# A change to a kernel

A Trainium2 kernel in raw Bass. Each change is traced through the code before it is run; then its result is given, and at the end why.

## The inputs

From the reference program:

~~~python
D_MODEL = 2048
BATCH = 1
SEQ = 256
DEPTH = 1
MEM_LEN = 256
GRID_W = 64
N_MIXERS = 4
GROUP_W = D_MODEL // N_MIXERS
ML_HEADS = 4
ML_DH = GROUP_W // ML_HEADS
ML_CHUNK = 64
ML_CONV = 3
HG_HEADS = 4
HG_DK = GROUP_W // HG_HEADS
HG_CHUNK = 16
FN_GROUPS = 4
FN_CH = GROUP_W // FN_GROUPS
NA_HEADS = 8
NA_DH = GROUP_W // NA_HEADS
NA_KH = 8
NA_KW = 16
XA_HEADS = 4
XA_DH = D_MODEL // XA_HEADS
MOE_GROUPS = 4
MOE_PER_GROUP = 8
MOE_EXPERTS = MOE_GROUPS * MOE_PER_GROUP
MOE_TOPK = 2
MOE_FF = D_MODEL // 4
MOE_BLOCK = 128
EPS = 1e-6
F32 = jnp.float32
IN_SIZES = (GROUP_W, GROUP_W, GROUP_W, GROUP_W, 4 * ML_HEADS,
            GROUP_W, GROUP_W, GROUP_W, GROUP_W, GROUP_W,
            GROUP_W,
            GROUP_W, GROUP_W, GROUP_W)
IN_W = 13 * GROUP_W + 4 * ML_HEADS
kernel_name = 'hybrid_parallel_heads_hmoe_encoder'
_drawn_inputs = setup_inputs
def setup_inputs(seed: int = 0) -> dict:
    key = jax.random.key(seed)
    ks = jax.random.split(key, 24)
    nrm = lambda k, shape, scale: jax.random.normal(k, shape, F32) * scale
    gain = lambda k, shape: 1.0 + 0.02 * jax.random.normal(k, shape, F32)
    gate_base = jnp.tile(jnp.concatenate([jnp.zeros((ML_HEADS,), F32), jnp.linspace(3.0, 6.0, ML_HEADS, dtype=F32)]), 2)
    dsc = D_MODEL ** -0.5
    return {
        'x': nrm(ks[0], (BATCH, SEQ, D_MODEL), 1.0),
        'mem': nrm(ks[1], (BATCH, MEM_LEN, D_MODEL), 1.0),
        'norm_mix': gain(ks[2], (DEPTH, D_MODEL)),
        'norm_cross': gain(ks[3], (DEPTH, D_MODEL)),
        'norm_ffn': gain(ks[4], (DEPTH, D_MODEL)),
        'norm_final': gain(ks[5], (D_MODEL,)),
        'norm_mem': gain(ks[6], (D_MODEL,)),
        'w_in': nrm(ks[7], (DEPTH, D_MODEL, IN_W), dsc),
        'mlstm_conv': nrm(ks[8], (DEPTH, ML_CONV, 2 * GROUP_W), ML_CONV ** -0.5),
        'mlstm_gate_bias': gate_base[None, :] + nrm(ks[9], (DEPTH, 4 * ML_HEADS), 0.1),
        'hgrn_lower_bound': nrm(ks[10], (DEPTH, GROUP_W), 0.1),
        'na_rpb': nrm(ks[11], (DEPTH, NA_HEADS, 2 * NA_KH - 1, 2 * NA_KW - 1), 0.05),
        'group_gain': gain(ks[12], (DEPTH, D_MODEL)),
        'w_out': nrm(ks[13], (DEPTH, D_MODEL, D_MODEL), dsc),
        'xa_wq': nrm(ks[14], (DEPTH, D_MODEL, D_MODEL), dsc),
        'xa_wk': nrm(ks[15], (DEPTH, D_MODEL, D_MODEL), dsc),
        'xa_wv': nrm(ks[16], (DEPTH, D_MODEL, D_MODEL), dsc),
        'xa_wo': nrm(ks[17], (DEPTH, D_MODEL, D_MODEL), dsc),
        'moe_router_group': nrm(ks[18], (DEPTH, D_MODEL, MOE_GROUPS), dsc),
        'moe_router_expert': nrm(ks[19], (DEPTH, D_MODEL, MOE_EXPERTS), dsc),
        'moe_w1': nrm(ks[20], (DEPTH, MOE_EXPERTS, D_MODEL, MOE_FF), dsc),
        'moe_w3': nrm(ks[21], (DEPTH, MOE_EXPERTS, D_MODEL, MOE_FF), dsc),
        'moe_w2': nrm(ks[22], (DEPTH, MOE_EXPERTS, MOE_FF, D_MODEL), MOE_FF ** -0.5),
    }
def setup_inputs(seed=0):
    import zlib
    import numpy as np
    out = dict(_drawn_inputs(seed))
    spreads = {}
    factors = {'norm_cross': 8.0, 'norm_final': 7.543, 'norm_mem': 8.0, 'na_rpb': 2.695, 'norm_ffn': 8.0}
    for name, (base, spread) in spreads.items():
        noise = np.random.default_rng([zlib.crc32(name.encode()), seed]).standard_normal(out[name].shape)
        drawn = base * np.exp(spread * noise) if base else spread * noise
        out[name] = jnp.asarray(drawn.astype(out[name].dtype))
    for name, factor in factors.items():
        out[name] = (out[name] * factor).astype(out[name].dtype)
    return out
~~~

## The kernel

This version passes the check below. Parts that the changes do not touch are left out, as marked.

~~~python
from contextlib import ExitStack
import numpy as np
import concourse.bass as bass
from concourse import mybir
ALU = mybir.AluOpType
ACT = mybir.ActivationFunctionType
AX = mybir.AxisListType
F32 = mybir.dt.float32
I32 = mybir.dt.int32
U32 = mybir.dt.uint32
U8 = mybir.dt.uint8
F32R = mybir.dt.float32r
P = 128
D = 2048
KT = D // P
T = 256
NT = T // P
GW = 512
NH = 4
CH = 4
NCH = KT // CH
RING_A = 4
# ... lines 23 to 42 left out
W_IN = [
# ... lines 44 to 49 left out
G_IN = len(W_IN)
G_WK, G_WV, G_WO, G_WQ, G_XO = G_IN, G_IN + 4, G_IN + 8, G_IN + 12, G_IN + 16
HG_LEVELS = 8
HG_LEAD = 3
G_ML = 7
NA_CHUNKS = [(3,), (4, 5), (6, 7), (8, 9), (10, 11), (12, 13), (14,), (15,)]
# ... lines 56 to 82 left out
    before = (c[:, None] < c[None, :]) * 1.0
# ... lines 84 to 101 left out
def flat(v):
    if len(v.shape) == 3:
        return v.rearrange("p a b -> p (a b)")
    return v.rearrange("p a b c -> p (a b c)")
# ... lines 106 to 109 left out
def program(nc, ins, out, dbg=None):
    dbg = dbg or {}
    with ExitStack() as ctx:
# ... lines 113 to 117 left out
        arena = Arena(sb("arena", [P, 202 * 256]))
        def at_r(name, kib, shape):
            return nc.alloc_sbuf_tensor_at(name, shape, F32R, offset=base + int(kib * 1024))
        ident = sb("ident", [P, P])
        cols = sb("cols", [P, 104])
        table = sb("table", [1, 128], I32)
        diag = sb("diag", [P, NT, P])
# ... lines 125 to 128 left out
        ps = ctx.enter_context(nc.psum_tensor("ps", [P, 8, 512], F32))
        h = arena(0, NT, D)
        ring_a = [arena(16 + 8 * i, CH, 512) for i in range(RING_A)]
# ... lines 132 to 145 stand in the diff
        buf["q"], buf["k"] = arena(128, NH, T), arena(132, NH, T)
        buf["mv"] = arena(136, NT, NH, P + 1)
        o = 140.25
        for n in ("mo", "hq", "hff", "hfb", "hi", "hg", "fu", "nq", "nk", "nv"):
# ... lines 150 to 178 left out
        yml = arena(124, NT, GW)
        fa = arena(112, NT, NH, 2, P)
# ... lines 181 to 187 stand in the diff
        qT = arena(80, KT, T)
        xp = [arena(128 + 2 * i, NT, T) for i in range(XA_H)]
# ... lines 190 to 202 left out
        before, ones, iota, iotap = (routec[:, 0:P], routec[:, P:2 * P], routec[:, 2 * P:2 * P + SLOTS],
                                     routec[:, 2 * P + SLOTS:])
# ... lines 205 to 233 left out
        S = {}
# ... lines 235 to 249 left out
        s_ring = [sem(f"ring_a{i}") for i in range(RING_A)]
        s_up = [[sem(f"ring_up{m}_{i}") for i in range(ECH)] for m in range(2)]
        s_dn = [sem(f"ring_dn{i}") for i in range(ECH)]
        block = ctx.enter_context(nc.Block())
# ... lines 254 to 260 stand in the diff
            else:
                base = G_IN + 4 * ((g - G_IN) // 4)
                w, c0 = ins[w_src[base]][0], 512 * (g - base)
            return w[i * CH * P:(i + 1) * CH * P, c0:c0 + 512].rearrange("(c p) n -> p c n", p=P)
# ... lines 265 to 271 left out
        def _(sp):
            for j in range(NT):
                sp.dma_start(x0[:, j, :], ins["x"][0, j * P:(j + 1) * P, :]).then_inc(S["x_half0" if j == 0 else "x_half1"], 16)
            sp.dma_start(ident[:], ins["c_eye"]).then_inc(S["eye_in"], 16)
            for n, name in enumerate(["norm_mix", "norm_cross", "norm_ffn", "norm_mem", "group_gain"]):
                src = ins[name] if name == "norm_mem" else ins[name][0]
                sp.dma_start(rows[n * KT:(n + 1) * KT, :], src.rearrange("(k p) -> k p", p=P)).then_inc(S["rows_in"], 16)
            sp.dma_start(rows[80:104, :], ins["mlstm_conv"][0].rearrange("t (c p) -> (t c) p", p=P)).then_inc(S["rows_in"], 16)
            sp.dma_start(ffn_gain[:], ins["norm_ffn"][0].rearrange("(p k) -> p k", k=KT)).then_inc(S["ffn_in"], 16)
            def load_dense(g):
                for i in range(NCH):
                    c = g * NCH + i
                    if c >= RING_A:
                        sp.wait_ge(S["chunk_used"], c - RING_A + 1)
                    sp.dma_start(ring_a[i], dense_chunk(g, i)).then_inc(s_ring[i], 16)
            for g in range(4):
                load_dense(g)
                if g == 0:
                    with nc.allow_non_contiguous_dma(reason="gate columns"):
                        sp.dma_start(wg, ins["w_in"][0][:, G_COL:G_COL + 16].rearrange("(c p) n -> p c n", p=P)).then_inc(S["wg_in"], 16)
                        sp.dma_start(gbias, ins["mlstm_gate_bias"][0].rearrange("(k h) -> h k", h=NH)).then_inc(S["gbias_in"], 16)
                    sp.dma_start(mem, ins["mem"][0].rearrange("(j p) d -> p j d", p=P)).then_inc(S["mem_in"], 16)
                    sp.dma_start(mixc, ins["c_mix"]).then_inc(S["cmix_in"], 16)
                    sp.dma_start(arena(188.25, 5 * 256), ins["c_dft"]).then_inc(S["cdft_in"], 16)
                    sp.dma_start(hmask_f, ins["c_masks"]).then_inc(S["cmask_in"], 16)
            for g in range(4, G_WO):
                load_dense(g)
            def load_up(e, n, m, i):
                if not (isinstance(n, int) and n == 0):
                    sp.wait_ge(S["up_used0" if m == 0 else "up_used1"], n * ECH + (i + 1 - ECH))
                sp.dma_start(ring_up[m][i], up_chunk(e, m, i)).then_inc(s_up[m][i], 16)
            def load_down(e, n, i):
                if not (isinstance(n, int) and n == 0):
                    sp.wait_ge(S["dn_used"], n * ECH + (i + 1 - ECH))
                sp.dma_start(ring_dn[i], down_chunk(e, i)).then_inc(s_dn[i], 16)
            def load_expert(e, n):
                for m in range(2):
                    for i in range(ECH):
# ... lines 310 to 318 stand in the diff
                sp.dma_start(wr[:, :, 0:NG], ins["moe_router_group"][0].rearrange("(c p) n -> p c n", p=P)).then_inc(S["wr_in"], 16)
                sp.dma_start(wr[:, :, NG:], ins["moe_router_expert"][0].rearrange("(c p) n -> p c n", p=P)).then_inc(S["wr_in"], 16)
            sp.dma_start(routec, ins["c_route"]).then_inc(S["route_in"], 16)
# ... lines 322 to 324 left out
            sp.wait_ge(S["chunk_used"], (G_XO + 4) * NCH)
# ... lines 326 to 329 left out
            sp.wait_ge(S["tab_dve"], 3)
# ... lines 331 to 335 left out
            sp.wait_ge(S["c_tp"], 1)
            sp.dma_start(fgain, ins["norm_final"].rearrange("(a d) -> a d", a=1).to_broadcast([P, D])).then_inc(S["fgain_in"], 16)
            for j in range(NT):
                sp.wait_ge(S["fin_dve"], j + 1)
                sp.dma_start(out[0, j * P:(j + 1) * P, :], res[:, j, :]).then_inc(S["out_done"], 16)
            sp.wait_ge(S["out_done"], 16 * NT)
        @block.gpsimd
        def _(pool):
            nc.gpsimd.memset(gone, 1.0).then_inc(S["pool_step"], 1)
# ... lines 345 to 352 left out
                nc.gpsimd.tensor_tensor(cut(hqk[s % 2]), cut(he[s % 2]), cut(buf["hff" if w == 0 else "hfb"]),
                                        ALU.mult).then_inc(S["h_mulk"], 1)
# ... lines 355 to 372 left out
        def _(pe):
            mm = nc.tensor.matmul
            def turn(n, src, scales, part=range(KT // 2)):
                for kk in part:
                    q = n * (KT // 2) + kk
                    if q >= 4:
                        pe.wait_ge(S["tp_act" if q % 2 == 0 else "tp_dve"], (q - 4) // 2 + 1)
                    o_ = bank(4 + kk % 4, 2, NT, P)
                    for u in range(2):
                        for j in range(NT):
                            k = 2 * kk + u
                            last = mm(o_[:, u, j, :], src[:, j, k * P:(k + 1) * P], scales[j], start=True, stop=True)
                    last.then_inc(S["tp_pe"], 1)
            def turn_split(n, src, scales, part=range(KT // 2)):
                for kk in part:
                    q = n * (KT // 2) + kk
                    if kk >= 4:
                        pe.wait_ge(S["ts_hi"], q - 3)
                        pe.wait_ge(S["ts_lo"], q - 3)
                    o_ = bank(4 + kk % 4, 2, NT, P)
                    for u in range(2):
                        for j in range(NT):
                            k = 2 * kk + u
                            last = mm(o_[:, u, j, :], src[:, j, k * P:(k + 1) * P], scales[j], start=True, stop=True)
                    last.then_inc(S["ts_pe"], 1)
            def turned_split(n, chunk):
                pe.wait_ge(S["ts_hi"], n * (KT // 2) + CH // 2 * (chunk + 1))
                pe.wait_ge(S["ts_lo"], n * (KT // 2) + CH // 2 * (chunk + 1))
            def group_turned(g0, n, turn_, at):
                pe.wait_ge(S["proj_a"], g0 + n + 1)
                pe.wait_ge(S["proj_b"], g0 + n + 1)
                turn_(at, h, [ident[:]] * 2, part=(2 * n, 2 * n + 1))
            def dense_split(g, feature_major, act, part=range(NCH)):
                b0 = 2 * (g % 2)
                a_hi, a_lo = act
                for i in part:
                    if i == 0 and g >= 2:
                        pe.wait_ge(S["proj_a"], g - 1)
                        pe.wait_ge(S["proj_b"], g - 1)
                    n_split, hi_ring = split_chunk(g, i)
                    for c in range(CH):
                        k, half = i * CH + c, 2 * n_split + c // 2
                        if c % 2 == 0:
                            pe.wait_ge(S["w_lo"], half + 1)
                        hi, lo = hi_ring[half % 4][:, c % 2, :], w_lo[i][:, c, :]
                        if feature_major:
                            for n in range(4):
                                o_ = ps[:, b0 + n // 2, (n % 2) * T:(n % 2 + 1) * T]
                                cut = slice(n * P, (n + 1) * P)
                                mm(o_, hi[:, cut], a_hi[:, k, :], start=(k == 0 and n % 2 == 0), stop=False, skip_group_check=True)
                                mm(o_, hi[:, cut], a_lo[:, k, :], start=False, stop=False, skip_group_check=True)
                                last = mm(o_, lo[:, cut], a_hi[:, k, :], start=False, stop=(k == KT - 1), skip_group_check=True)
                        else:
                            for j in range(NT):
                                o_, rows_ = ps[:, b0 + j, :], slice(j * P, (j + 1) * P)
                                mm(o_, a_hi[:, k, rows_], hi, start=(k == 0), stop=False)
# ... lines 429 to 453 stand in the diff
            for j in range(NT):
# ... lines 455 to 465 left out
            def ml_gates():
# ... lines 467 to 474 left out
                pe.wait_ge(S["silu_act"], 2)
                pe.wait_ge(S["pool_step"], 2)
                pe.wait_ge(S["proj_a"], 3)
                pe.wait_ge(S["proj_b"], 3)
# ... lines 479 to 489 left out
            def ml_values(hd):
                for w in range(2):
                    pe.wait_ge(S["ml_sw"], 2 * hd + w + 1)
                    if hd >= 1:
                        pe.wait_ge(S["ml_y"], hd)
# ... lines 495 to 498 left out
                    for j, tile, u, a, z in parts:
# ... lines 500 to 506 stand in the diff
                    x_hi, x_lo = split[G_IN]
# ... lines 508 to 520 left out
                if G_ML <= g < G_ML + NH:
# ... lines 522 to 530 stand in the diff
                for g in range(NH):
# ... lines 532 to 551 stand in the diff
            pe.wait_ge(S["hp_act"], 8)
            pe.wait_ge(S["silu_act"], 4)
            for hd in range(NH):
                for u in range(NT):
                    last = mm(bank(4 + u, NH, P)[:, hd, :], hqk[1][:, hd, u * P:(u + 1) * P],
                              buf["hq"][:, hd, u * P:(u + 1) * P], start=True, stop=True)
            last.then_inc(S["h_pe"], 1)
# ... lines 559 to 565 stand in the diff
                    pe.wait_ge(S["h_cp"], s)
                qk = hqk[s % 2]
                b0 = 6 - 2 * (s % 2)
# ... lines 569 to 578 left out
            for j in range(NT):
                for hd in range(NH):
                    for u in range(NT):
                        last = mm(bank(4 + j, NH, P)[:, hd, :], decay_to[:, u, hd, j * P:(j + 1) * P],
                                  buf["hi"][:, u, hd * P:(hd + 1) * P], start=(u == 0), stop=(u == NT - 1))
# ... lines 584 to 590 stand in the diff
                    pe.wait_ge(S["h_oev"], 2)
# ... lines 592 to 612 left out
                for u in range(2):
                    for s in range(NT):
                        last = mm(bank(6, 2, NA_D)[:, u, :], npt[:, u, s, :], buf["nv"][:, s, (2 * i + u) * NA_D:(2 * i + u + 1) * NA_D],
                                  start=(s == 0), stop=(s == NT - 1))
# ... lines 617 to 639 stand in the diff
                for j in range(NT):
                    for c in range(NH):
                        last = mm(bank(4 + hd, NT, T)[:, j, :], qT[:, 4 * hd + c, j * P:(j + 1) * P], kT[:, 4 * hd + c, :],
# ... lines 643 to 673 left out
            pe.wait_ge(S["xs_od"], XA_H)
# ... lines 675 to 684 stand in the diff
                    last = mm(bank(4, NT, 36)[:, j, :], xT[:, k_, j * P:(j + 1) * P], wr[:, k_, :], start=(k_ == 0), stop=(k_ == KT - 1))
# ... lines 686 to 704 left out
            mm(ps[0:1, 6, P:2 * P], ost, ident[:], start=True, stop=True).then_inc(S["r_pe"], 1)
# ... lines 706 to 809 left out
        def _(act):
            fn = nc.scalar.activation
            steps, calls = [0], [0]
            def step(ins_):
                steps[0] += 1
                ins_.then_inc(S["act_step"], 1)
                act.wait_ge(S["act_step"], steps[0])
# ... lines 817 to 831 left out
            def turned(n, dst, gain, part=range(KT // 2)):
                for kk in part[::2]:
                    act.wait_ge(S["tp_pe"], n * (KT // 2) + kk + 1)
                    for u in range(2):
                        k = 2 * kk + u
                        last = fn(dst[:, k, :], ps[:, 4 + kk % 4, u * T:(u + 1) * T], ACT.Copy, scale=cols[:, gain * KT + k:gain * KT + k + 1])
                    last.then_inc(S["tp_act"], 1)
            def turned_hi(n, dst, gain, part=range(KT // 2)):
                for kk in part:
                    act.wait_ge(S["ts_pe"], n * (KT // 2) + kk + 1)
                    for u in range(2):
                        k = 2 * kk + u
                        last = fn(dst[:, k, :], ps[:, 4 + kk % 4, u * T:(u + 1) * T], ACT.Copy, scale=cols[:, gain * KT + k:gain * KT + k + 1])
                    last.then_inc(S["ts_hi"], 1)
            def high(g, part):
                for i in part:
                    act.wait_ge(s_ring[i], 16 * (g + 1))
                    if g * NCH + i >= 2:
                        act.wait_ge(S["chunk_used"], g * NCH + i - 1)
                    n, hi_ring = split_chunk(g, i)
                    for u in range(2):
                        fn(hi_ring[(2 * n + u) % 4][:], ring_a[i][:, 2 * u:2 * u + 2, :], ACT.Copy).then_inc(S["w_hi"], 1)
# ... lines 854 to 906 left out
            def ml_normaliser(hd):
                if hd >= 1:
                    act.wait_ge(S["ml_y"], hd)
                for w in range(2):
                    act.wait_ge(S["ml_pv"], 2 * hd + w + 1)
                    fn(st[:, 44 + 2 * w:46 + 2 * w], bank(7 if w == 0 else 5, NT, P + 1)[:, :, P], ACT.Abs).then_inc(S["ml_den"], 1)
            for g in range(G_IN + 1):
# ... lines 914 to 917 left out
                if g == 1:
                    act.wait_ge(S["mem_in"], 16)
                    act.wait_ge(S["ts_lo"], KT // 2)
# ... lines 921 to 924 left out
                if G_ML < g <= G_ML + NH:
# ... lines 926 to 955 stand in the diff
            act.wait_ge(S["h_o"], 1)
            fn(y[:, 0, GW:2 * GW], ps[:, 4, :], ACT.Copy).then_inc(S["h_oev"], 1)
            rsqrt(NT * NH)
            rsqrt(NT)
            for m in range(NA_H // 2 * NT):
                act.wait_ge(S["na_max"], m + 1)
                if m >= 1:
                    act.wait_ge(S["na_t"], m)
# ... lines 964 to 985 stand in the diff
                    if n < 4:
                        high(g0 + n, (0, 1))
                    if n >= 2:
# ... lines 989 to 997 stand in the diff
            def xa_exp(hd):
# ... lines 999 to 1004 left out
            def xa_turned(hd):
                act.wait_ge(S["xs_t"], hd + 1)
                fn(flat(xpt[hd]), ps[:, 4 + hd, :], ACT.Copy).then_inc(S["xs_tev"], 1)
            def xa_out_hi(hd):
                b0 = 2 * (hd % 2)
                act.wait_ge(S["xs_o"], hd + 1)
                fn(split[G_XO][0][:, 4 * hd:4 * hd + 4, :].rearrange("p c t -> p (c t)"), flat(ps[:, b0:b0 + 2, :]), ACT.Copy).then_inc(S["xs_oa"], 1)
# ... lines 1012 to 1025 left out
            xa_turned(2)
            xa_out_hi(1)
# ... lines 1028 to 1037 stand in the diff
            for j in range(NT):
                step(fn(gexp, logit[:, j, 0:NG], ACT.Exp, bias=negm[:, j:j + 1], accum_out=gsum[:, j:j + 1]))
            act.wait_ge(S["r_dve"], 2)
            fn(vdif, vdif, ACT.Exp).then_inc(S["r_act"], 1)
            act.wait_ge(S["ffn_in"], 16)
            for k in range(0, KT, 2):
                act.wait_ge(S["g_pe"], k + 1)
                fn(xsT[:, k, 0:SLOTS], ps[:, 4 + k % 4, :], ACT.Copy, scale=ffn_gain[:, k:k + 1]).then_inc(S["g_act"], 1)
            act.wait_ge(S["sg_pe"], 1)
            fn(flat(selgT), flat(ps[:, 4:6, :]), ACT.Copy).then_inc(S["sg_act"], 1)
# ... lines 1048 to 1051 left out
            def up_out(n, m):
# ... lines 1053 to 1055 left out
                fn(up_ev[:, m, :], ps[:, m, :], ACT.Copy).then_inc(S["ev_g" if m == 0 else "ev_u"], 1)
            def silu(n):
# ... lines 1058 to 1060 left out
                fn(flat(sg), flat(bank(2, ECH, EB)), ACT.Silu).then_inc(S["e_sg"], 1)
# ... lines 1062 to 1111 left out
        def _(dve):
            V = nc.vector
            steps, calls, norms = [0], [0], [0]
            def step(ins_):
                steps[0] += 1
                ins_.then_inc(S["dve_step"], 1)
                dve.wait_ge(S["dve_step"], steps[0])
# ... lines 1119 to 1136 left out
            def turned(n, dst, gain, part=range(KT // 2)):
                for kk in part[1::2]:
                    dve.wait_ge(S["tp_pe"], n * (KT // 2) + kk + 1)
                    for u in range(2):
                        k = 2 * kk + u
                        last = V.tensor_scalar(dst[:, k, :], ps[:, 4 + kk % 4, u * T:(u + 1) * T],
                                               cols[:, gain * KT + k:gain * KT + k + 1], None, ALU.mult)
                    last.then_inc(S["tp_dve"], 1)
            def turned_lo(n, dst, hi, gain, part=range(KT // 2)):
                for kk in part:
                    dve.wait_ge(S["ts_hi"], n * (KT // 2) + kk + 1)
                    for u in range(2):
                        k = 2 * kk + u
                        last = V.scalar_tensor_tensor(dst[:, k, :], ps[:, 4 + kk % 4, u * T:(u + 1) * T],
                                                      cols[:, gain * KT + k:gain * KT + k + 1], hi[:, k, :].bitcast(F32),
                                                      ALU.mult, ALU.subtract)
                    last.then_inc(S["ts_lo"], 1)
            def low(g, part):
                for i in part:
                    n, hi_ring = split_chunk(g, i)
                    for u in range(2):
                        dve.wait_ge(S["w_hi"], 2 * n + u + 1)
                        V.tensor_tensor(w_lo[i][:, 2 * u:2 * u + 2, :], ring_a[i][:, 2 * u:2 * u + 2, :],
                                        hi_ring[(2 * n + u) % 4][:].bitcast(F32), ALU.subtract).then_inc(S["w_lo"], 1)
            def dense_out(g, dst, scale=1.0):
                dve.wait_ge(S["chunk_used"], NCH * (g + 1))
                src = ps[:, 2 * (g % 2) + 1, :] if len(dst.shape) == 2 else bank(2 * (g % 2) + 1, NH, P)
                (V.tensor_copy(dst, src) if scale == 1.0 else V.tensor_scalar(dst, src, scale, None, ALU.mult)).then_inc(S["proj_b"], 1)
            def dense_add(g, n):
                dve.wait_ge(S["chunk_used"], NCH * (g + 1))
                for j in range(NT):
                    hv = h[:, j, GW * n:GW * (n + 1)]
# ... lines 1169 to 1175 stand in the diff
                for j in range(NT):
                    last = V.tensor_scalar(yv[:, j, :], yv[:, j, :], st[:, 24 + j:25 + j], None, ALU.mult)
                last.then_inc(S["y_done"], 1)
            def w_in_out(g, name, fm, _, scale):
# ... lines 1180 to 1189 left out
                if g == 1:
                    dve.wait_ge(S["proj_a"], 2)
                    dve.wait_ge(S["proj_b"], 2)
# ... lines 1193 to 1258 left out
            def ml_output(hd):
# ... lines 1260 to 1268 left out
                last.then_inc(S["ml_y"], 1)
            for g in range(G_IN + 1):
# ... lines 1271 to 1274 left out
                if g == 1:
                    dve.wait_ge(S["ts_pe"], KT // 2)
# ... lines 1277 to 1281 left out
                    dve.wait_ge(S["cmix_in"], 16)
                if G_ML < g <= G_ML + NH:
# ... lines 1284 to 1297 stand in the diff
            dve.wait_ge(S["proj_b"], G_IN)
# ... lines 1299 to 1320 stand in the diff
            def decay(s):
                w, half = s // HG_LEVELS, 1 << (s % HG_LEVELS)
# ... lines 1323 to 1327 left out
                if w == 0:
                    V.tensor_tensor(e0_, mid, b0_, ALU.subtract)
                    V.tensor_tensor(e1_, b1_, mid, ALU.subtract).then_inc(S["h_sub"], 1)
                else:
                    V.tensor_tensor(e0_, b0_, mid, ALU.subtract)
                    V.tensor_tensor(e1_, mid, b1_, ALU.subtract).then_inc(S["h_sub"], 1)
# ... lines 1334 to 1341 left out
            def scores(s):
# ... lines 1343 to 1345 left out
                b0 = 6 - 2 * (s % 2)
                if lev == HG_LEVELS - 1:
                    o_ = decay_to[:, w, :, P:2 * P] if w == 0 else decay_to[:, w, :, 0:P]
                    V.tensor_copy(o_, bank(b0, NH, P)).then_inc(S["h_cp"], 1)
                else:
                    for u in range(NT):
                        last = V.copy_predicated(decay_to[:, u, :, u * P:(u + 1) * P], bc_mid(hmask[:, w, lev, :], NH), bank(b0 + u, NH, P))
# ... lines 1353 to 1358 stand in the diff
            last.then_inc(S["h_cp"], 1)
            for s in range(2 * HG_LEVELS):
# ... lines 1361 to 1366 stand in the diff
                    g = G_WK + (s - 1 + HG_LEAD) // NCH
                    dense_out(g, flat(kT[:, 4 * (g - G_WK) + 2:4 * (g - G_WK) + 4, :]))
            scores(2 * HG_LEVELS - 1)
            dve.wait_ge(S["h_o"], 1)
            V.tensor_copy(y[:, 1, GW:2 * GW], ps[:, 5, :]).then_inc(S["h_oev"], 1)
# ... lines 1372 to 1378 stand in the diff
            for j in range(NT):
                yj = yh[:, j, :].rearrange("p (h d) -> p h d", h=NH)
                last = V.tensor_tensor(yj, yj, bc_last(st[:, 24 + NH * j:24 + NH * (j + 1)], P), ALU.mult)
            step(last)
            dve.wait_ge(S["silu_act"], 5)
            step(V.tensor_tensor(yh, yh, buf["hg"], ALU.mult))
            group_norm(1)
            for m in range(NA_H // 2 * NT):
# ... lines 1387 to 1391 left out
                V.tensor_tensor(grid(ns), grid(ps[:, 4::3, 0:T]), win.unsqueeze(1).unsqueeze(1).to_broadcast([P, 2, 4, GRID_W]),
                                ALU.add).then_inc(S["na_m"], 1)
# ... lines 1394 to 1401 stand in the diff
                    c0 = 3 * GW + (2 * i + u) * NA_D
                    V.tensor_scalar(y[:, j, c0:c0 + NA_D], bank(6, 2, NA_D)[:, u, :], st[:, 44 + u:45 + u], None, ALU.mult).then_inc(S["na_y"], 1)
                if m in NA_OUT:
                    n = NA_OUT[m]
                    dense_out(G_WV + n, v[:, 1, GW * n:GW * (n + 1)])
# ... lines 1407 to 1418 stand in the diff
                for n in range(first, 5):
                    if n < 4:
                        low(g0 + n, (0, 1))
                    if n >= 1:
                        dense_add(g0 + n - 1, n - 1)
                    if n >= 2:
# ... lines 1425 to 1433 stand in the diff
            def xa_max(hd):
# ... lines 1435 to 1447 left out
            def xa_out_lo(hd):
                b0 = 2 * (hd % 2)
                heads = lambda x: x[:, 4 * hd:4 * hd + 4, :].rearrange("p c t -> p (c t)")
                dve.wait_ge(S["xs_oa"], hd + 1)
                V.tensor_tensor(heads(split[G_XO][1]), flat(ps[:, b0:b0 + 2, :]), heads(split[G_XO][0]).bitcast(F32),
                                ALU.subtract).then_inc(S["xs_od"], 1)
# ... lines 1454 to 1465 left out
            xa_out_lo(0)
            xa_diag(3)
# ... lines 1468 to 1475 stand in the diff
            dve.wait_ge(S["route_in"], 16)
# ... lines 1477 to 1668 left out
~~~

## The check

Each version is built for the chip and then run in the instruction-level simulator with its race detector on. The run must end, and the outputs must be finite and agree with the reference within bounds. A version can fail by a data race, a semaphore race, a deadlock, NaN or inf, wrong values, a read of memory that it has not written, or a refusal by the build. The simulator fills memory that was never written with NaN and refuses most reads of bytes that still belong to an earlier tile.

## Change 1, to the kernel above

~~~diff
--- before.py
+++ after.py
@@ -132,14 +132,14 @@
         w_lo = [at_r(f"w_lo{i}", 16 + 8 * i, [P, CH, 512]) for i in range(RING_A)]
         w_hi = [[at_r(f"w_hi{n}{i}", kib + 4 * i, [P, CH // 2, 512]) for i in range(4)] for n, kib in enumerate((0, 168))]
         split = {G_IN: (at_r("x_hi", 64, [P, KT, T]), at_r("x_lo", 48, [P, KT, T])),
-                 G_WO: (at_r("y_hi", 136, [P, KT, T]), at_r("y_lo", 64, [P, KT, T])),
+                 G_WK: (at_r("m_hi", 96, [P, KT, T]), at_r("m_lo", 128, [P, KT, T])),
+                 G_WO: (at_r("y_hi", 136, [P, KT, T]), at_r("y_lo", 96, [P, KT, T])),
                  G_WQ: (at_r("q_hi", 152, [P, KT, T]), at_r("q_lo", 48, [P, KT, T])),
                  G_XO: (at_r("o_hi", 136, [P, KT, T]), at_r("o_lo", 64, [P, KT, T]))}
         xT = arena(48, KT, T)
-        memT = arena(64, KT, T)
         mem = arena(80, NT, D)
         y = mem
-        kT = arena(96, KT, T)
+        kT = arena(64, KT, T)
         x0 = arena(112, NT, D)
         v = arena(112, NT, D)
         buf = {}
@@ -181,7 +181,7 @@
         hb = [arena(48, NH, T), arena(52, NH, T)]
         hqk = [arena(56, NH, T), arena(60, NH, T)]
         he = [arena(112, NH, T), arena(116, NH, T)]
-        htmp = arena(120, NH, T)
+        htmp = [arena(120, NH, T), arena(56, NH, T)]
         hone = arena(124, T)
         nbias = [arena(144.25, 2, T), arena(146.25, 2, T)]
         ns, npr, npt = arena(148.25, 2, T), arena(150.25, 2, T), arena(152.25, 2, NT, P)
@@ -254,7 +254,7 @@
         w_src = {G_WK: "xa_wk", G_WV: "xa_wv", G_WO: "w_out", G_WQ: "xa_wq", G_XO: "xa_wo"}
         g1, g3, g2 = ins["moe_w1"][0], ins["moe_w3"][0], ins["moe_w2"][0]
         def split_chunk(g, i):
-            return (g * NCH + i, w_hi[0]) if g < G_IN else ((g - G_WO + G_IN) * NCH + i, w_hi[1])
+            return g * NCH + i, w_hi[0 if g < G_WO else 1]
         def dense_chunk(g, i):
             if g < G_IN:
                 w, c0 = ins["w_in"][0], W_IN[g][2]
@@ -310,9 +310,10 @@
                         load_up(e, n, m, i)
                 for i in range(ECH):
                     load_down(e, n, i)
-            sp.wait_ge(S["chunk_used"], G_IN * NCH)
+            load_dense(G_WO)
+            sp.wait_ge(S["chunk_used"], G_WO * NCH)
             sp.dma_start(h, ins["x"][0].rearrange("(j p) d -> p j d", p=P)).then_inc(S["x_in"], 16)
-            for g in range(G_WO, G_XO + 4):
+            for g in range(G_WO + 1, G_XO + 4):
                 load_dense(g)
             sp.wait_ge(S["xs_o"], XA_H)
             with nc.allow_non_contiguous_dma(reason="router columns"):
@@ -429,25 +430,6 @@
                                 mm(o_, a_hi[:, k, rows_], lo, start=False, stop=False)
                                 last = mm(o_, a_lo[:, k, rows_], hi, start=False, stop=(k == KT - 1))
                     last.then_inc(S["chunk_used"], 1)
-            def dense(g, feature_major, act, part=range(NCH)):
-                b0 = 2 * (g % 2)
-                for i in part:
-                    if i == 0 and g >= 2:
-                        pe.wait_ge(S["proj_a"], g - 1)
-                        pe.wait_ge(S["proj_b"], g - 1)
-                    pe.wait_ge(s_ring[i], 16 * (g + 1))
-                    for c in range(CH):
-                        k = i * CH + c
-                        if feature_major:
-                            for n in range(4):
-                                last = mm(ps[:, b0 + n // 2, (n % 2) * T:(n % 2 + 1) * T], ring_a[i][:, c, n * P:(n + 1) * P],
-                                          act[:, k, :], start=(k == 0 and n % 2 == 0), stop=(k == KT - 1),
-                                          skip_group_check=True)
-                        else:
-                            for j in range(NT):
-                                last = mm(ps[:, b0 + j, :], act[:, k, j * P:(j + 1) * P], ring_a[i][:, c, :],
-                                          start=(k == 0), stop=(k == KT - 1))
-                    last.then_inc(S["chunk_used"], 1)
             pe.wait_ge(S["eye_in"], 16)
             pe.wait_ge(S["rows_in"], 16 * 6)
             mm(ps[:, 0, 0:104], rows[0:104, :], ident[0:104, 0:104], start=True, stop=True).then_inc(S["cols_pe"], 1)
@@ -500,7 +482,7 @@
                         last = mm(o_[:, j, :], msw[w][:, tile, :], buf["mv"][:, u, hd, :], start=a, stop=z)
                     last.then_inc(S["ml_pv"], 1)
             for g, (name, fm, _, _) in enumerate(W_IN):
-                if g >= 1:
+                if 1 <= g < G_IN - 1:
                     dense_split(g, fm, split[G_IN])
                 if g == 3:
                     pe.wait_ge(S["wg_lo"], 1)
@@ -522,9 +504,11 @@
                     ml_values(g - G_ML)
                 if G_ML - 1 <= g < G_ML - 1 + NH:
                     ml_scores(g - G_ML + 1)
+            last_in = lambda i: dense_split(G_IN - 1, W_IN[-1][1], split[G_IN], part=[i])
+            last_in(0)
             pe.wait_ge(S["cdft_in"], 16)
-            pe.wait_ge(S["proj_a"], G_IN)
-            pe.wait_ge(S["proj_b"], G_IN)
+            pe.wait_ge(S["proj_a"], G_IN - 1)
+            pe.wait_ge(S["proj_b"], G_IN - 1)
             pe.wait_ge(S["ml_y"], NH)
             pe.wait_ge(S["ml_den"], 2 * NH)
             for j in range(NT):
@@ -532,20 +516,24 @@
                     last = mm(bank(4 + 2 * j + g // 2, 2, 2 * P)[:, g % 2, :], buf["fu"][:, g, j * P:(j + 1) * P], dft_c,
                               start=True, stop=True)
             last.then_inc(S["fn_pe"], 1)
+            last_in(1)
             pe.wait_ge(S["fn_act"], 1)
             pe.wait_ge(S["fn_dve"], 1)
             pe.wait_ge(S["mem_in"], 16)
             pe.wait_ge(S["diag_dve"], 2)
-            turn(0, mem, [diag[:, j, :] for j in range(NT)])
-            pe.wait_ge(S["tp_act"], 4)
-            pe.wait_ge(S["tp_dve"], 4)
+            m_scales = [diag[:, j, :] for j in range(NT)]
+            turn_split(1, mem, m_scales, part=range(4))
+            last_in(2)
+            turn_split(1, mem, m_scales, part=range(4, 8))
+            last_in(3)
+            turned_split(1, NCH - 1)
             for j in range(NT):
                 for n, (tab, u) in enumerate([(0, 0), (0, 1), (1, 0), (1, 1)]):
                     last = mm(ps[:, 4 + j, :], dft_t[:, tab, u, j * P:(j + 1) * P], fa[:, u, :, tab, :],
                               start=(n == 0), stop=(n == 3))
             last.then_inc(S["fn_pe"], 1)
             for c in range(HG_LEAD):
-                dense(G_WK, True, memT, part=[c])
+                dense_split(G_WK, True, split[G_WK], part=[c])
             pe.wait_ge(S["fn_act"], 2)
             pe.wait_ge(S["fn_dve"], 2)
             pe.wait_ge(S["hp_dve"], 3)
@@ -559,7 +547,7 @@
             for s in range(2 * HG_LEVELS):
                 w, lev = s // HG_LEVELS, s % HG_LEVELS
                 g, c = G_WK + (s + HG_LEAD) // NCH, (s + HG_LEAD) % NCH
-                dense(g, g < G_WV, memT, part=[c])
+                dense_split(g, g < G_WV, split[G_WK], part=[c])
                 pe.wait_ge(S["h_mulq"], s + 1)
                 pe.wait_ge(S["h_mulk"], s + 1)
                 if s >= 1:
@@ -584,7 +572,7 @@
             last.then_inc(S["h_o"], 1)
             def chunk_of_wv(part):
                 for c in part:
-                    dense(G_WV + c // NCH, False, memT, part=[c % NCH])
+                    dense_split(G_WV + c // NCH, False, split[G_WK], part=[c % NCH])
             for m in range(NA_H // 2 * NT):
                 i, j = m // NT, m % NT
                 if m == 0:
@@ -617,23 +605,23 @@
                 last.then_inc(S["na_o"], 1)
             pe.wait_ge(S["y_done"], 3)
             pe.wait_ge(S["na_y"], 16)
-            turn_split(1, y, [ident[:]] * 2, part=range(4))
+            turn_split(2, y, [ident[:]] * 2, part=range(4))
             for i in range(NCH):
-                turned_split(1, i)
+                turned_split(2, i)
                 dense_split(G_WO, False, split[G_WO], part=[i])
                 if i == 1:
                     pe.wait_ge(S["y_done"], 4)
                 if i < 2:
-                    turn_split(1, y, [ident[:]] * 2, part=(2 * i + 4, 2 * i + 5))
+                    turn_split(2, y, [ident[:]] * 2, part=(2 * i + 4, 2 * i + 5))
             for n in range(1, 4):
                 dense_split(G_WO + n, False, split[G_WO])
                 if n >= 1:
-                    group_turned(G_WO, n - 1, turn_split, 2)
+                    group_turned(G_WO, n - 1, turn_split, 3)
             for i in range(NCH):
-                pe.wait_ge(S["ts_lo"], 2 * KT // 2 + 2 * (i + 1))
+                turned_split(3, i)
                 dense_split(G_WQ, True, split[G_WQ], part=[i])
                 if i == 0:
-                    group_turned(G_WO, 3, turn_split, 2)
+                    group_turned(G_WO, 3, turn_split, 3)
             def xa_scores(hd):
                 pe.wait_ge(S["proj_a"], G_WQ + hd + 1)
                 pe.wait_ge(S["proj_b"], G_WQ + hd + 1)
@@ -675,10 +663,10 @@
             for n in range(4):
                 dense_split(G_XO + n, False, split[G_XO])
                 if n >= 1:
-                    group_turned(G_XO, n - 1, turn, 1)
-            group_turned(G_XO, 3, turn, 1)
-            pe.wait_ge(S["tp_act"], 8)
-            pe.wait_ge(S["tp_dve"], 8)
+                    group_turned(G_XO, n - 1, turn, 0)
+            group_turned(G_XO, 3, turn, 0)
+            pe.wait_ge(S["tp_act"], 4)
+            pe.wait_ge(S["tp_dve"], 4)
             pe.wait_ge(S["wr_in"], 32)
             for j in range(NT):
                 for k_ in range(KT):
@@ -926,30 +914,44 @@
                     ml_normaliser(g - G_ML - 1)
                 if G_ML <= g < G_ML + NH:
                     ml_decays(g - G_ML)
-                if 1 <= g < G_IN:
+                if 1 <= g < G_IN - 1:
                     high(g, (2, 3))
-            act.wait_ge(S["fn_pe"], 1)
-            fn(fa[:, 0].rearrange("p g c n -> p (g c n)"), flat(ps[:, 4:6, :]), ACT.Copy).then_inc(S["fn_act"], 1)
-            turned(0, memT, 3)
+                if g == G_IN - 1:
+                    act.wait_ge(S["fn_pe"], 1)
+                    fn(fa[:, 0].rearrange("p g c n -> p (g c n)"), flat(ps[:, 4:6, :]), ACT.Copy).then_inc(S["fn_act"], 1)
+                    high(g, (2,))
+                    act.wait_ge(S["pool_step"], 2)
+                    turned_hi(1, split[G_WK][0], 3, part=range(4))
+                    high(g, (3,))
+                    turned_hi(1, split[G_WK][0], 3, part=range(4, 8))
+                    high(G_WK, (0,))
+            act.wait_ge(S["ml_y"], NH)
+            gates_f = [flat(buf[name]) for name in ("hff", "hfb")]
+            for w in range(2):
+                fn(flat(htmp[w]), gates_f[w], ACT.Abs).then_inc(S["hp_act"], 1)
+            for w in range(2):
+                act.wait_ge(S["hp_act"], w + 1)
+                fn(flat(htmp[w]), flat(htmp[w]), ACT.Exp, scale=-1.0).then_inc(S["hp_act"], 1)
+            high(G_WK, (1,))
+            for w in range(2):
+                act.wait_ge(S["hp_act"], w + 3)
+                fn(flat(htmp[w]), flat(htmp[w]), ACT.Ln, bias=1.0).then_inc(S["hp_act"], 1)
             act.wait_ge(S["fn_pe"], 2)
             fn(y[:, 0, 2 * GW:3 * GW], ps[:, 4, :], ACT.Copy).then_inc(S["fn_act"], 1)
-            for w, name in enumerate(("hff", "hfb")):
-                f = flat(buf[name])
-                if w == 1:
-                    act.wait_ge(S["hp_act"], 4)
-                act.wait_ge(S["ml_y"], NH)
-                fn(flat(htmp), f, ACT.Abs).then_inc(S["hp_act"], 1)
-                act.wait_ge(S["hp_act"], 4 * w + 1)
-                fn(flat(htmp), flat(htmp), ACT.Exp, scale=-1.0).then_inc(S["hp_act"], 1)
-                act.wait_ge(S["hp_act"], 4 * w + 2)
-                fn(flat(htmp), flat(htmp), ACT.Ln, bias=1.0).then_inc(S["hp_act"], 1)
+            high(G_WK, (2,))
+            for w in range(2):
                 act.wait_ge(S["hp_dve"], w + 1)
-                fn(f, flat(htmp), ACT.Exp).then_inc(S["hp_act"], 1)
+                fn(gates_f[w], flat(htmp[w]), ACT.Exp).then_inc(S["hp_act"], 1)
+            high(G_WK, (3,))
             for _ in range(2):
                 rsqrt(NT)
+            def high_of(c):
+                if c < 2 * KT:
+                    high(G_WK + c // NCH, (c % NCH,))
             for s in range(2 * HG_LEVELS):
                 act.wait_ge(S["h_sub"], s + 1)
                 fn(flat(he[s % 2]), flat(he[s % 2]), ACT.Exp).then_inc(S["h_exp"], 1)
+                high_of(s + HG_LEAD + 1)
                 if (s + HG_LEAD) % NCH == 3:
                     g = G_WK + (s + HG_LEAD) // NCH
                     dense_out(g, flat(kT[:, 4 * (g - G_WK):4 * (g - G_WK) + 2, :]))
@@ -964,22 +966,25 @@
                     act.wait_ge(S["na_r"], m)
                 for u in range(2):
                     fn(npr[:, u, :], ns[:, u, :], ACT.Exp, bias=st[:, 52 + u:53 + u], accum_out=st[:, 54 + u:55 + u]).then_inc(S["na_p"], 1)
+                for c in NA_CHUNKS[m][1:]:
+                    high_of(KT + c)
                 act.wait_ge(S["na_t"], m + 1)
                 if m >= 1:
                     act.wait_ge(S["na_o"], m)
                 fn(npt.rearrange("p u s t -> p (u s t)"), ps[:, 5, :], ACT.Copy).then_inc(S["na_tev"], 1)
+                high_of(KT + NA_CHUNKS[m][-1] + 1)
                 if m in NA_OUT:
                     n = NA_OUT[m]
                     dense_out(G_WV + n, v[:, 0, GW * n:GW * (n + 1)])
             act.wait_ge(S["na_o"], NA_H // 2 * NT)
             act.wait_ge(S["na_y"], 16)
             high(G_WO, (0,))
-            turned_hi(1, split[G_WO][0], 4, part=range(4))
+            turned_hi(2, split[G_WO][0], 4, part=range(4))
             high(G_WO, (1,))
-            turned_hi(1, split[G_WO][0], 4, part=(4, 5))
+            turned_hi(2, split[G_WO][0], 4, part=(4, 5))
             rsqrt(NT)
             high(G_WO, (2,))
-            turned_hi(1, split[G_WO][0], 4, part=(6, 7))
+            turned_hi(2, split[G_WO][0], 4, part=(6, 7))
             high(G_WO, (3,))
             def groups(g0, turned_, *args, first=0):
                 for n in range(first, 5):
@@ -989,9 +994,9 @@
                         turned_(*args, part=range(2 * n - 4, 2 * n - 2))
                     if n < 4:
                         high(g0 + n, (2, 3))
-            groups(G_WO, turned_hi, 2, split[G_WQ][0], 1, first=1)
+            groups(G_WO, turned_hi, 3, split[G_WQ][0], 1, first=1)
             high(G_WQ, (0, 1))
-            turned_hi(2, split[G_WQ][0], 1, part=range(6, 8))
+            turned_hi(3, split[G_WQ][0], 1, part=range(6, 8))
             high(G_WQ, (2, 3))
             squares(h, arena(184, D))
             rsqrt(NT)
@@ -1028,10 +1033,10 @@
             xa_turned(3)
             xa_out_hi(2)
             xa_out_hi(3)
-            groups(G_XO, turned, 1, xT, 2)
+            groups(G_XO, turned, 0, xT, 2)
             act.wait_ge(S["proj_a"], G_XO + 4)
             act.wait_ge(S["proj_b"], G_XO + 4)
-            turned(1, xT, 2, part=range(6, 8))
+            turned(0, xT, 2, part=range(6, 8))
             squares(h)
             rsqrt(NT)
             act.wait_ge(S["r_dve"], 1)
@@ -1169,7 +1174,7 @@
                     V.tensor_tensor(hv, ps[:, 2 * (g % 2) + j, :], hv, ALU.add).then_inc(S["proj_a" if j == 0 else "proj_b"], 1)
             def group_norm(m):
                 yv = y[:, :, GW * m:GW * (m + 1)]
-                gtmp = arena(128, NT, GW)
+                gtmp = arena(164.25, NT, GW)
                 step(V.tensor_tensor(gtmp, yv, yv, ALU.mult))
                 step(V.tensor_reduce(st[:, 0:NT], gtmp, AX.X, ALU.add))
                 rsqrt(NT, 1.0 / GW)
@@ -1284,14 +1289,22 @@
                     ml_output(g - G_ML - 1)
                 if G_ML <= g < G_ML + NH:
                     ml_weights(g - G_ML)
-                if 1 <= g < G_IN:
+                if 1 <= g < G_IN - 1:
                     low(g, (2, 3))
-            dve.wait_ge(S["fn_pe"], 1)
-            V.tensor_copy(fa[:, 1].rearrange("p g c n -> p (g c n)"), flat(ps[:, 6:8, :])).then_inc(S["fn_dve"], 1)
-            turned(0, memT, 3)
-            dve.wait_ge(S["ml_y"], NH)
-            dve.wait_ge(S["silu_act"], 3)
-            step(V.tensor_tensor(y[:, :, 0:GW], yml, buf["mo"], ALU.mult))
+                if g == G_IN - 1:
+                    dve.wait_ge(S["ml_y"], NH)
+                    dve.wait_ge(S["silu_act"], 3)
+                    step(V.tensor_tensor(yml, yml, buf["mo"], ALU.mult))
+                    dve.wait_ge(S["fn_pe"], 1)
+                    V.tensor_copy(fa[:, 1].rearrange("p g c n -> p (g c n)"), flat(ps[:, 6:8, :])).then_inc(S["fn_dve"], 1)
+                    low(g, (2,))
+                    turned_lo(1, split[G_WK][1], split[G_WK][0], 3, part=range(4))
+                    low(g, (3,))
+                    turned_lo(1, split[G_WK][1], split[G_WK][0], 3, part=range(4, 8))
+                    low(G_WK, (0,))
+            low(G_WK, (1,))
+            dve.wait_ge(S["ts_pe"], KT)
+            step(V.tensor_copy(y[:, :, 0:GW], yml))
             dve.wait_ge(S["fn_pe"], 2)
             V.tensor_copy(y[:, 1, 2 * GW:3 * GW], ps[:, 5, :]).then_inc(S["fn_dve"], 1)
             dve.wait_ge(S["proj_a"], G_IN)
@@ -1299,22 +1312,20 @@
             step(V.memset(hone, 1.0))
             for w, name in enumerate(("hff", "hfb")):
                 f = flat(buf[name])
-                dve.wait_ge(S["hp_act"], 4 * w + 3)
-                step(V.scalar_tensor_tensor(flat(he[w]), f, 0.0, flat(htmp), ALU.min, ALU.subtract))
-                V.tensor_tensor(flat(htmp), flat(he[w]), f, ALU.subtract).then_inc(S["hp_dve"], 1)
+                dve.wait_ge(S["hp_act"], w + 5)
+                step(V.scalar_tensor_tensor(flat(he[w]), f, 0.0, flat(htmp[w]), ALU.min, ALU.subtract))
+                V.tensor_tensor(flat(htmp[w]), flat(he[w]), f, ALU.subtract).then_inc(S["hp_dve"], 1)
+            for w in range(2):
                 for c in range(NH):
                     o_, i_ = hb[w][:, c, :], he[w][:, c, :]
                     if w == 1:
                         o_, i_ = o_[:, ::-1], i_[:, ::-1]
                     last = V.tensor_tensor_scan(o_, hone, i_, 0.0, ALU.mult, ALU.add)
                 step(last)
+                if w == 0:
+                    low(G_WK, (2,))
             dve.wait_ge(S["hp_act"], 8)
             V.tensor_tensor(flat(hqk[1]), flat(buf["hff"]), flat(buf["hfb"]), ALU.add).then_inc(S["hp_dve"], 1)
-            group_norm(0)
-            dve.wait_ge(S["fn_act"], 2)
-            dve.wait_ge(S["fn_dve"], 2)
-            dve.wait_ge(S["y_done"], 1)
-            group_norm(2)
             def halves(x, half):
                 vv = flat(x).rearrange("p (b u t) -> p b u t", u=2, t=half)
                 return vv[:, :, 0, :], vv[:, :, 1, :]
@@ -1353,6 +1364,15 @@
                     last.then_inc(S["h_cp"], 1)
             dve.wait_ge(S["silu_act"], 4)
             decay(0)
+            low(G_WK, (3,))
+            group_norm(0)
+            dve.wait_ge(S["fn_act"], 2)
+            dve.wait_ge(S["fn_dve"], 2)
+            dve.wait_ge(S["y_done"], 1)
+            group_norm(2)
+            def low_of(c):
+                if c < 2 * KT:
+                    low(G_WK + c // NCH, (c % NCH,))
             dve.wait_ge(S["h_pe"], 1)
             for u in range(NT):
                 last = V.tensor_copy(decay_to[:, u, :, u * P:(u + 1) * P], bank(4 + u, NH, P))
@@ -1361,6 +1381,7 @@
                 if s + 1 < 2 * HG_LEVELS:
                     decay(s + 1)
                 queries(s)
+                low_of(s + HG_LEAD + 1)
                 if s >= 1:
                     scores(s - 1)
                 if s >= 1 and (s - 1 + HG_LEAD) % NCH == 3:
@@ -1372,7 +1393,7 @@
             dve.wait_ge(S["h_oev"], 2)
             dve.wait_ge(S["y_done"], 2)
             yh = y[:, :, GW:2 * GW]
-            sq = arena(128, NT, GW)
+            sq = arena(164.25, NT, GW)
             step(V.tensor_tensor(sq, yh, yh, ALU.mult))
             step(V.tensor_reduce(st[:, 0:NT * NH], sq.rearrange("p j (h d) -> p (j h) d", h=NH), AX.X, ALU.add))
             rsqrt(NT * NH, 1.0 / P)
@@ -1394,8 +1415,11 @@
                 dve.wait_ge(S["na_m"], m + 1)
                 step(V.tensor_reduce(st[:, 52:54], ns, AX.X, ALU.max))
                 V.tensor_scalar(st[:, 52:54], st[:, 52:54], -1.0, None, ALU.mult).then_inc(S["na_max"], 1)
+                for c in NA_CHUNKS[m][1:]:
+                    low_of(KT + c)
                 dve.wait_ge(S["na_p"], 2 * m + 2)
                 V.reciprocal(st[:, 44:46], st[:, 54:56]).then_inc(S["na_r"], 1)
+                low_of(KT + NA_CHUNKS[m][-1] + 1)
                 dve.wait_ge(S["na_r"], m + 1)
                 dve.wait_ge(S["na_o"], m + 1)
                 for u in range(2):
@@ -1407,12 +1431,12 @@
             dve.wait_ge(S["na_y"], 16)
             dve.wait_ge(S["y_done"], 3)
             low(G_WO, (0,))
-            turned_lo(1, split[G_WO][1], split[G_WO][0], 4, part=range(4))
+            turned_lo(2, split[G_WO][1], split[G_WO][0], 4, part=range(4))
             low(G_WO, (1,))
-            turned_lo(1, split[G_WO][1], split[G_WO][0], 4, part=(4, 5))
+            turned_lo(2, split[G_WO][1], split[G_WO][0], 4, part=(4, 5))
             group_norm(3)
             low(G_WO, (2,))
-            turned_lo(1, split[G_WO][1], split[G_WO][0], 4, part=(6, 7))
+            turned_lo(2, split[G_WO][1], split[G_WO][0], 4, part=(6, 7))
             low(G_WO, (3,))
             dve.wait_ge(S["x_in"], 16)
             def add_groups(g0, turned_, *args, first=0):
@@ -1425,9 +1449,9 @@
                         turned_(*args, part=range(2 * n - 4, 2 * n - 2))
                     if n < 4:
                         low(g0 + n, (2, 3))
-            add_groups(G_WO, turned_lo, 2, split[G_WQ][1], split[G_WQ][0], 1, first=1)
+            add_groups(G_WO, turned_lo, 3, split[G_WQ][1], split[G_WQ][0], 1, first=1)
             low(G_WQ, (0, 1))
-            turned_lo(2, split[G_WQ][1], split[G_WQ][0], 1, part=range(6, 8))
+            turned_lo(3, split[G_WQ][1], split[G_WQ][0], 1, part=range(6, 8))
             low(G_WQ, (2, 3))
             row_rms()
             step(V.tensor_scalar(st[:, 62:64], st[:, 24:26], XA_D ** -0.5, None, ALU.mult))
@@ -1468,8 +1492,8 @@
             xa_out_lo(1)
             xa_out_lo(2)
             xa_out_lo(3)
-            add_groups(G_XO, turned, 1, xT, 2)
-            turned(1, xT, 2, part=range(6, 8))
+            add_groups(G_XO, turned, 0, xT, 2)
+            turned(0, xT, 2, part=range(6, 8))
             row_rms()
             step(V.tensor_copy(st[:, 40:42], st[:, 24:26]))
             dve.wait_ge(S["r_pe"], 1)
~~~

### Trace

1. Hunks in order.
 - Splits: adds `m_hi` 96–112 KiB and `m_lo` 128–144; moves `y_lo` to 96–112 and `kT` to 64–80; drops `memT`.
 - `htmp` becomes a pair, 120–124 and 56–60.
 - `split_chunk` gives n = g*NCH+i for every g, with `w_hi[0]` below G_WO.
 - Sync: `load_dense(G_WO)` first, then a wait for G_WO*NCH, then the load of `h`.
 - PE: `dense` removed; the last w_in group is cut into `last_in(0..3)`; mem turns through `turn_split(1,…)`; y becomes turn 2, q turn 3, and the final `turn` 0.
 - Act: new g == G_IN-1 block, reordered `hp_act`, `high_of`.
 - DVE: matching `low`/`turned_lo`, product kept in `yml`, `gtmp` and `sq` at 164.25, later group norms, `low_of`.

2. Numbering of the split stream. G_IN is 13 (ten names from `mo` to `nv`, plus q, k and mv). `high` must run in order of n, because `w_hi` is waited as 2n+u+1. Group 12 runs chunks 2 and 3 in the block, then G_WK chunks 0, 1, 2, 3. The loop's `high_of(s + HG_LEAD + 1)` gives 4 at s=0, 11 at s=7 and 19 at s=15. In the attention loop m=0 gives 20; m=1 gives 21, 22; m=4 gives 27, 28; m=5 gives 29, 30; m=6 gives 31; m=7 asks for 32 and `if c < 2 * KT` drops it. G_WO follows at n=84, relative 32. DVE mirrors this list exactly, so no index is missed or doubled.

3. Can the new order at group 12 deadlock? `last_in(0)` and `last_in(1)` need the low halves of chunks 48 and 49. The loop top that makes them is left out, but the block starts at chunk 2. PE's DFT waits for proj 12, the output of group 11. `high(12,(2,))` waits `chunk_used` 49, which is `last_in(0)`. `turned_hi` of parts 0–3 waits `ts_pe` 9..12, issued after `last_in(1)`. `high(12,(3,))` waits 50, already met. Parts 4–7 come after `last_in(2)`, whose low halves DVE makes before `turned_lo`. PE at kk=4 has q=12 and waits `ts_hi` and `ts_lo` 9, met by part 0. `high(G_WK,(0,))` waits 51, which is `last_in(2)`. No cycle.

4. PSUM in that stretch. Group 12 uses banks 0–1. The DFT fills 4–7, and `fn_act` 1 and `fn_dve` 1 drain them before parts 0–3. The second DFT writes 4–5 after `turned_split(1, NCH - 1)`, so `ts_hi` and `ts_lo` are both 16. The banks are free.

5. Is anything overwritten by `htmp[1]` at 56–60? It covers `x_lo` k=8..11, chunk 2 of the group, and `last_in(3)` reads only 60–64. Act has passed `chunk_used` 51 by then, so even without the hidden g=13 output chunk 2 is finished. `hqk[0]` shares these bytes, but its first write comes behind an Act exp of the level loop, queued after the last read of `htmp[1]`; ScalarE's queue is strict FIFO, as the Trainium skill's TensorE page says. `hb` at 48–56 is written after `fn_pe` 2, behind `last_in(3)`.

6. `m_lo` at 128–144 covers q, k, mv and `mo`. `step(V.tensor_tensor(yml, yml, buf["mo"]…))` precedes `turned_lo`, and the PE readers of q, k, mv precede `fn_pe` 1. `m_hi` is written only after `ts_pe` 9, behind `fn_dve` 1 and thus all of DVE's `ml_y` work. The place of `decay_to` is in left-out lines; nothing printed puts it under `m_hi` or `m_lo`.

7. `y` aliases `mem`. The first DVE write, `y[:, :, 0:GW]`, waits `ts_pe` KT = 16, when the last mem turn has completed; Act's write waits `fn_pe` 2. `yml` is copied out in a `step` before `memset(hone)` at 124.

8. `hp_act` counts: Abs 1, 2; first Exp 3, 4; Ln 5, 6; last Exp 7, 8. Waits w+1, w+3 and DVE's w+5 each name the right producer. DVE raises `hp_dve` 1 and 2 before the scans, and `hp_act` 8 is waited before `hqk[1]`. Act reads both gate tensors earlier than before; the `ts_pe` chain gives it proj 12, so groups 0..11 are written. W_IN's order is left out.

9. Does the G_WK start close? PE chunk 1 needs `low(G_WK,(1,))`, from `high` 1, which waits 52 = `last_in(3)`. Chunk 2's `high` waits 53, chunk 0. Chunk 3's waits 54, chunk 1. DVE runs `low` 2 between the scans and `low` 3 after `decay(0)`; PE needs chunk 3 only at s=0. In the loop, `high_of(s+4)` needs relative chunk s+2, used at the head of PE step s-1. Act's `dense_out` at s needs chunk s+3, whose low part DVE made in iteration s-1. For s=7 that is chunk 10, from iteration 6. Closed.

10. Attention loop at m=1: DVE signals `na_max` 2, then waits `w_hi` for chunk 21. Act does its exps first, then `high_of(21)`, which needs chunk 19 used. PE's exact place for these chunks is left out; if both stood before the scores, chunk 21 would block. The `[1:]` cut suggests otherwise, and the printed lines show no cycle.

11. `gtmp` 164.25–168.25 KiB runs 256 bytes into `w_hi[1][0]` at 168. In `group_norm(3)` that is a real overlap. G_WO chunk 0 has n=84, slots 0 and 1. DVE has passed `turned_lo` of parts (4, 5), whose `ts_pe` follows PE chunk 0, so that slot is read out. Chunk 2 rewrites slot 0 by `high(G_WO,(2,))`, after Act's `rsqrt(NT)`, which pairs with DVE's; both `gtmp` uses are `step`s before it. Chunk 1 uses slots 2 and 3. Ordered both ways. The earlier norms find `w_hi[1]` unused and `fu` read by `fn_pe` 1.

12. `kT` at 64–80 lies over `x_hi`; it is first written at s=0, after group 12. It also lies under `o_lo`: `xa_out_lo(hd)` writes k=4hd..4hd+3, exactly the head whose scores preceded `xs_o` hd+1. Heads above it stay intact. `y_lo` replaces `m_hi` after all G_WV matmuls.

13. `h` at 0–16 lies over `w_hi[0]`. Its load waits `chunk_used` G_WO*NCH = 84, the last G_WV use. The G_WO preload's last chunk, 87, waits 84 too, which PE reaches without it. Final turns: q=0..7 and waits of 4 on `tp_act` and `tp_dve` match one turn set. Turns 2 and 3 count `ts_*` to 24 and 32.

14. Weighing: no fault is found in the printed lines. The riskiest access is `gtmp` over `w_hi[1][0]`, closed by `rsqrt(NT)` standing before `high(G_WO, (2,))`. Residual risk lies in the hidden places of `decay_to`, the attention tiles and the PE chunk positions. The forecast is a pass.

Verdict before the run: it passes the check (chance of passing: 77 in 100).

### Result

The version failed with a data race.

~~~text
RaceCondition: Single-core race (core 0)
WRITE(m_hi_63) without proper synchronization with prior op WRITE(arena) which is Pool instruction #5, but this WRITE is only synchronized with Pool instructions through #4.
Prior Instruction I-517 :  PL Memset out=[dt.float32@arena_set+26624:[[51712, 128], [1, 256]]] mode=Const constant=1065353216  update:S[pool_step]++1
Current Instruction I-7133 : ACT Activation wait:S[ts_pe]>=5 out=[dt.float32r@m_hi_63_set+2048:[[4096, 128], [1, 256]]] in=[dt.float32@ps_set+2048:[[4096, 128], [1, 256]], 0, dt.float32@cols_set+8:[[104, 128], [1, 1]], 0] func=ActivationFunctionType.Copy 
~~~

## Trying a fix

The ScalarE write waits `ts_pe` 5, reads bank 4 (`ps` offset 2048) and scales by `cols` element 8: that is `turned_hi(0, …)`, kk=4, k=8, gain 0, the turn of x. Its output, `m_hi` offset 2048, is k=8 at 104 KiB, where Pool's memset (26624/256 = 104) put 1.0. The x turn should write `x_hi` at 64. `G_WK, … = G_IN, …` makes both names 13, so the added dictionary entry `G_WK: (at_r("m_hi"…` replaces `G_IN: (at_r("x_hi"…`, and every `split[G_IN]` becomes mem's pair. A wait on Pool would only hide this: both operands would still share one pair. A repair needs a distinct key. Left-out lines likely read `split[G_IN]`, while mem's uses are all printed, so mem's key changes, at its definition and at all seven uses.

~~~diff
--- before.py
+++ after.py
@@ -133,5 +133,5 @@
         w_hi = [[at_r(f"w_hi{n}{i}", kib + 4 * i, [P, CH // 2, 512]) for i in range(4)] for n, kib in enumerate((0, 168))]
         split = {G_IN: (at_r("x_hi", 64, [P, KT, T]), at_r("x_lo", 48, [P, KT, T])),
-                 G_WK: (at_r("m_hi", 96, [P, KT, T]), at_r("m_lo", 128, [P, KT, T])),
+                 "mem": (at_r("m_hi", 96, [P, KT, T]), at_r("m_lo", 128, [P, KT, T])),
                  G_WO: (at_r("y_hi", 136, [P, KT, T]), at_r("y_lo", 96, [P, KT, T])),
                  G_WQ: (at_r("q_hi", 152, [P, KT, T]), at_r("q_lo", 48, [P, KT, T])),
@@ -534,5 +534,5 @@
             last.then_inc(S["fn_pe"], 1)
             for c in range(HG_LEAD):
-                dense_split(G_WK, True, split[G_WK], part=[c])
+                dense_split(G_WK, True, split["mem"], part=[c])
             pe.wait_ge(S["fn_act"], 2)
             pe.wait_ge(S["fn_dve"], 2)
@@ -548,5 +548,5 @@
                 w, lev = s // HG_LEVELS, s % HG_LEVELS
                 g, c = G_WK + (s + HG_LEAD) // NCH, (s + HG_LEAD) % NCH
-                dense_split(g, g < G_WV, split[G_WK], part=[c])
+                dense_split(g, g < G_WV, split["mem"], part=[c])
                 pe.wait_ge(S["h_mulq"], s + 1)
                 pe.wait_ge(S["h_mulk"], s + 1)
@@ -573,5 +573,5 @@
             def chunk_of_wv(part):
                 for c in part:
-                    dense_split(G_WV + c // NCH, False, split[G_WK], part=[c % NCH])
+                    dense_split(G_WV + c // NCH, False, split["mem"], part=[c % NCH])
             for m in range(NA_H // 2 * NT):
                 i, j = m // NT, m % NT
@@ -922,7 +922,7 @@
                     high(g, (2,))
                     act.wait_ge(S["pool_step"], 2)
-                    turned_hi(1, split[G_WK][0], 3, part=range(4))
+                    turned_hi(1, split["mem"][0], 3, part=range(4))
                     high(g, (3,))
-                    turned_hi(1, split[G_WK][0], 3, part=range(4, 8))
+                    turned_hi(1, split["mem"][0], 3, part=range(4, 8))
                     high(G_WK, (0,))
             act.wait_ge(S["ml_y"], NH)
@@ -1299,7 +1299,7 @@
                     V.tensor_copy(fa[:, 1].rearrange("p g c n -> p (g c n)"), flat(ps[:, 6:8, :])).then_inc(S["fn_dve"], 1)
                     low(g, (2,))
-                    turned_lo(1, split[G_WK][1], split[G_WK][0], 3, part=range(4))
+                    turned_lo(1, split["mem"][1], split["mem"][0], 3, part=range(4))
                     low(g, (3,))
-                    turned_lo(1, split[G_WK][1], split[G_WK][0], 3, part=range(4, 8))
+                    turned_lo(1, split["mem"][1], split["mem"][0], 3, part=range(4, 8))
                     low(G_WK, (0,))
             low(G_WK, (1,))
~~~

The x turn writes `x_hi` and `x_lo` again, away from Pool's tile, and mem's turn keeps `m_hi` and `m_lo`, behind `ts_pe` 9 and `pool_step` 2. No count, address or wait changes. The first fault stopped the run early, so the rest of the change is still untested: `decay_to` may lie under `m_lo`, and the attention chunks or `gtmp` at 164.25 could hide a second fault. The printed order supports a pass. Chance of passing: 80 in 100.

The patched version passed the check.

The run confirms that separate keys cure the fault, with the whole change kept; the patched version was not run on a chip. The forecast's "No count, address or wait changes" is false against the failing version: the x turn and its readers move to `x_hi` and `x_lo`. The "seven uses" are seven lines with nine lookups. That left-out lines read `split[G_IN]` was a guess. No other printed place needs mending.

## Why change 1 failed

A Python dictionary keeps one value per equal key, and the later entry wins. Before the change no entry was keyed `G_WK`: memory used `memT`, so `split[G_IN]` stayed x's pair.

A chip would be harmed whichever write lands first: the low halves of x lay at 128–144 KiB under `q`, `k`, `mv` and part of `mo`. Whatever the order of `W_IN`, most are written before the last input group reads x (not run).

The trace in hindsight. No step checked the dictionary's keys. Step 1 wrote "adds `m_hi` 96–112 KiB and `m_lo` 128–144", taking the entry as added when it replaced one. Step 2 even worked out "G_IN is 13", and the line that sets `G_WK` to `G_IN` is printed; evaluating both keys would have shown one entry lost.

Step 5, where it says that `htmp[1]` covers chunk 2 of the group and that `last_in(3)` reads only 60–64, is false for the failing version, and the opening of step 12 rests on the same premise. Both take the input activations to be in `x_lo` and `x_hi`. The rest of step 12, on `o_lo` and `y_lo`, does not depend on it.

Step 6 followed only the memory turn into `m_lo` and missed x living there while the projections land. Its sentence that `m_hi` is written only after `ts_pe` 9 is false: the message shows a write of `m_hi` that waits only for `ts_pe` 5. Of the tiles placed in left-out lines it asked only about `decay_to`, though the added Act wait on `pool_step` hinted at a Pool write under `m_hi`. Step 9's example for `s=7` is a slip without effect: Act calls `dense_out` in that loop only at s = 0, 4, 8 and 12. Step 14's riskiest access, `gtmp` over `w_hi[1][0]`, was not the fault; the patched version keeps it and passes.

To carry over. When a change adds an entry to a dictionary keyed by named constants, evaluate every key to a number and check that no two are equal; then resolve each old lookup again to the buffer it now returns.
